# A change to a kernel

A Trainium2 kernel in raw Bass. Each change is traced through the code before it is run; then its result is given, and at the end why.

## The inputs

From the reference program:

~~~python
D_MODEL = 1024
BATCH = 1
SEQ = 1024
DEPTH = 2
GRID_W = 64
CTX_LEN = 256
HEAD_DIM = 64
ATT_WIDTH = D_MODEL // 2
ATT_HEADS = ATT_WIDTH // HEAD_DIM
LRU_WIDTH = D_MODEL // 2
LRU_BLOCKS = 8
LRU_BLOCK = LRU_WIDTH // LRU_BLOCKS
LRU_CONV = 4
LRU_PAD = (2, 1)
LRU_C = 8.0
IN_WIDTH_EVEN = 3 * ATT_WIDTH + 2 * LRU_WIDTH
WIN_ROWS_MAX = 8
WIN_COLS = 16
Q_ROWS = 2
SC_WIDTH = D_MODEL
SC_CONV = 3
SC_PAD = (1, 1)
FFN_HIDDEN = ((8 * D_MODEL + 3 * 256 - 1) // (3 * 256)) * 256
N_EVEN = (DEPTH + 1) // 2
N_ODD = DEPTH // 2
EPS = 1e-6
kernel_name = "hybrid_na_rglru_shortconv_dit"
_drawn_inputs = setup_inputs
def setup_inputs(seed: int = 0) -> dict:
    key = jax.random.key(seed)
    ks = iter(jax.random.split(key, 32))
    D = D_MODEL
    f32 = jnp.float32
    def nrm(shape, s):
        return s * jax.random.normal(next(ks), shape, f32)
    u = jax.random.uniform(next(ks), (N_EVEN, 2, LRU_WIDTH), f32, minval=0.9, maxval=0.999)
    p = u ** (1.0 / LRU_C)
    lam = jnp.log(p) - jnp.log1p(-p)
    return {
        "x": nrm((BATCH, SEQ, D), 1.0),
        "c": nrm((BATCH, D), 1.0),
        "ctx": nrm((BATCH, CTX_LEN, D), 1.0),
        "c_ctx": nrm((D,), 1.0),
        "mod_w": nrm((DEPTH, D, 6 * D), D ** -0.5),
        "mod_b": nrm((DEPTH, 6 * D), 0.02),
        "norm1_g": 1.0 + nrm((DEPTH, D), 0.05),
        "norm2_g": 1.0 + nrm((DEPTH, D), 0.05),
        "ffn_w_gu": nrm((DEPTH, D, 2 * FFN_HIDDEN), D ** -0.5),
        "ffn_w_down": nrm((DEPTH, FFN_HIDDEN, D), FFN_HIDDEN ** -0.5),
        "e_w_in": nrm((N_EVEN, D, IN_WIDTH_EVEN), D ** -0.5),
        "e_w_out": nrm((N_EVEN, ATT_WIDTH + LRU_WIDTH, D), (ATT_WIDTH + LRU_WIDTH) ** -0.5),
        "e_conv_w": nrm((N_EVEN, LRU_CONV, LRU_WIDTH), LRU_CONV ** -0.5),
        "e_conv_b": nrm((N_EVEN, LRU_WIDTH), 0.02),
        "e_lru_wr": nrm((N_EVEN, 2, LRU_BLOCKS, LRU_BLOCK, LRU_BLOCK), LRU_BLOCK ** -0.5),
        "e_lru_br": nrm((N_EVEN, 2, LRU_WIDTH), 0.02),
        "e_lru_wi": nrm((N_EVEN, 2, LRU_BLOCKS, LRU_BLOCK, LRU_BLOCK), LRU_BLOCK ** -0.5),
        "e_lru_bi": nrm((N_EVEN, 2, LRU_WIDTH), 0.02),
        "e_lru_lam": lam,
        "e_rpb": nrm((N_EVEN, ATT_HEADS, 2 * WIN_ROWS_MAX - 1, 2 * WIN_COLS - 1), 0.1),
        "o_w_in": nrm((N_ODD, D, 3 * SC_WIDTH), D ** -0.5),
        "o_conv_w": nrm((N_ODD, SC_CONV, SC_WIDTH), SC_CONV ** -0.5),
        "o_w_out": nrm((N_ODD, SC_WIDTH, D), SC_WIDTH ** -0.5),
        "final_g": 1.0 + nrm((D,), 0.05),
    }
def setup_inputs(seed=0):
    import zlib
    import numpy as np
    out = dict(_drawn_inputs(seed))
    spreads = {}
    factors = {'norm2_g': 2.744, 'e_lru_br': 8.0, 'e_lru_bi': 8.0, 'e_rpb': 8.0}
    for name, (base, spread) in spreads.items():
        noise = np.random.default_rng([zlib.crc32(name.encode()), seed]).standard_normal(out[name].shape)
        drawn = base * np.exp(spread * noise) if base else spread * noise
        out[name] = jnp.asarray(drawn.astype(out[name].dtype))
    for name, factor in factors.items():
        out[name] = (out[name] * factor).astype(out[name].dtype)
    return out
~~~

## The kernel

This version passes the check below. Parts that the changes do not touch are left out, as marked.

~~~python
from contextlib import ExitStack
import concourse.bass as bass
from concourse import mybir
ALU = mybir.AluOpType
ACT = mybir.ActivationFunctionType
AX_X = mybir.AxisListType.X
F32 = mybir.dt.float32
F32R = mybir.dt.float32r
P = 128
EPS = 1e-6
FAR = 1e30
GRID = 64
HALF = 512
UNIT = 1024
# ... lines 15 to 26 left out
def backbone(nc, t):
    x, context, out = t["x"], t["ctx"], t["out"]
    _, SEQ, D = x.shape
    CTX = context.shape[1]
    FT = D // P
    TT = SEQ // P
    CT = CTX // P
    KEYS = CTX + SEQ
    LT = t["e_conv_b"].shape[1] // P
    HID = t["ffn_w_down"].shape[1]
    ROUNDS = HID // (2 * P)
    _, HEADS, NR, NC = t["e_rpb"].shape
    MODS = 6
# ... lines 40 to 42 left out
    with es:
# ... lines 44 to 47 left out
        def at(kb, name, shape, dt=F32):
            with ExitStack() as s:
                if kb:
                    s.enter_context(nc.sbuf_tensor("below_" + name, [P, int(kb * 256)], F32))
                return s.enter_context(nc.sbuf_tensor(name, shape, dt))
        h_spill = nc.dram_tensor("h_spill", (P, FT, SEQ), F32, kind="Internal").ap()
        q_spill = nc.dram_tensor("q_spill", (LT, P, SEQ), F32, kind="Internal").ap()
        k_spill = nc.dram_tensor("k_spill", (LT, P, KEYS), F32, kind="Internal").ap()
# ... lines 56 to 59 left out
        q_raw = at(21, "q_raw", [P, SEQ])
        v_raw = at(25, "v_raw", [P, TT + CT, P])
        y_f = at(32, "y_f", [P, LT, SEQ])
        r_f = at(48, "r_f", [P, LT, SEQ])
        pt_hi0 = at(64, "pt_hi0", [P, 4, 7, P], F32R)
        pt_lo0 = at(78, "pt_lo0", [P, 4, 7, P], F32R)
        low_ctx = at(92, "low_ctx", [P, HEADS * TT])
        low_all = at(92.25, "low_all", [P, HEADS * TT])
        sums = at(92.5, "sums", [P, HEADS * TT])
        inv = at(92.75, "inv", [P, HEADS * TT])
        inv_rows = at(93, "inv_rows", [P, HALF])
        act_hi = keep("act_hi", [P, FT, SEQ], F32R)
        mod_ring = at(0, "mod_ring", [P, 4, UNIT])
        mod_row = at(16, "mod_row", [2, 2, UNIT])
        act_lo = keep("act_lo", [P, FT, SEQ], F32R)
        w_hi4 = keep("w_hi4", [P, 4, UNIT], F32R)
        w_lo4 = keep("w_lo4", [P, 4, UNIT], F32R)
        raw = keep("raw", [P, 2, UNIT])
        ident = keep("ident", [P, P])
        ones = keep("ones", [P, P])
        mod_bias = keep("mod_bias", [P, 2 * MODS, FT])
        mods = keep("mods", [P, 2 * MODS, FT])
# ... lines 82 to 93 left out
        h = at(0, "h", [P, FT, SEQ])
        w_hi2 = at(32, "w_hi2", [P, 2, UNIT], F32R)
        w_lo2 = at(40, "w_lo2", [P, 2, UNIT], F32R)
# ... lines 97 to 104 left out
        far_rows = at(96, "far_rows", [P, HEADS * NR * GRID * GRID // (4 * P)])
        rpb_neg = at(99.75, "rpb_neg", [HEADS * NR, NC])
        hid_hi = at(64, "hid_hi", [P, 2, SEQ], F32R)
        hid_lo = at(72, "hid_lo", [P, 2, SEQ], F32R)
        silu_g = at(80, "silu_g", [P, 2, HALF])
        hid_f = at(84, "hid_f", [P, 2, HALF])
        mod_in_f = at(88, "mod_in_f", [P, 2, UNIT])
        mod_acc_f = at(60, "mod_acc_f", [P, UNIT])
        z_hi = at(64, "z_hi", [P, 2, SEQ], F32R)
        z_lo = at(72, "z_lo", [P, 2, SEQ], F32R)
        cg_sb = at(80, "cg_sb", [P, 2, HALF])
        conv_t = at(84, "conv_t", [P, SEQ])
        z_f = at(88, "z_f", [P, 2, HALF])
        t_pad = at(92, "t_pad", [P, SEQ + 2])
# ... lines 119 to 124 left out
        mod_in_p = [at(kb, f"mod_in_p{j}", [P, UNIT]) for j, kb in enumerate((32, 36, 58, 62))]
        mod_acc_p = at(44, "mod_acc_p", [P, UNIT])
        g_gelu = at(40, "g_gelu", [P, SEQ])
# ... lines 128 to 133 left out
        EDGE = 14 * GRID
        MID = 10 * GRID
        MID0 = EDGE + CTX
        WIDE = MID + CTX
        assert WIDE == 896 and WIDE <= UNIT
        q_st = at(0, "q_st", [P, 2, SEQ], F32R)
        k_hi = at(8, "k_hi", [P, 2, KEYS], F32R)
        k_lo = at(18, "k_lo", [P, 2, KEYS], F32R)
        probs = [at(28 + 3.5 * j, f"probs{j}", [P, WIDE]) for j in range(3)]
        pt_hi = [pt_hi0, at(38.5, "pt_hi1", [P, 4, 7, P], F32R)]
        pt_lo = [pt_lo0, at(52.5, "pt_lo1", [P, 4, 7, P], F32R)]
        bias_t = at(66.5, "bias_t", [P, 2, MID0 + MID])
# ... lines 146 to 155 stand in the diff
        U_F0 = U_O + 2 * FT
        U_S = U_F0 + 6 * ROUNDS
        U_F1 = U_S + 4 * FT
        U_END = U_F1 + 6 * ROUNDS
        s_par, s_ident, s_turn, s_par_t = sem("par_landed"), sem("ident_made"), sem("x_turned"), sem("par_turned")
        s_cond, s_param = sem("cond_ready"), sem("par_placed")
        s_x = [sem(f"x_landed{j}") for j in range(TT + CT)]
        s_xpa, s_xpd = sem("x_placed_by_act"), sem("x_placed_by_dve")
        s_mod = [sem(f"mod_landed{j}") for j in range(4)]
        s_modmm, s_modrow, s_modt, s_modset = sem("mod_summed"), sem("mod_row_ready"), sem("mod_turned"), sem("mod_set")
        s_mu = (sem("mod_unit_landed0"), sem("mod_unit_landed1"))
        s_mp = [sem(f"mod_part_landed{j}") for j in range(4)]
        s_macc, s_mfin, s_mset = sem("mod_unit_added"), sem("mod_totals_ready"), sem("mod_vector_set")
        s_const = sem("constants_ready")
        s_raw = (sem("raw_landed0"), sem("raw_landed1"))
        s_hi, s_split = sem("unit_hi"), sem("unit_split")
# ... lines 172 to 181 left out
        s_rst, s_rin = sem("lru_stored"), sem("lru_reloaded")
        s_v, s_vev = sem("v_done"), sem("v_evacuated")
        s_ylh, s_yll = sem("lru_hi"), sem("lru_lo")
# ... lines 185 to 190 left out
        s_hraw, s_hd, s_hstep = sem("qk_landed"), sem("qk_split"), sem("qk_hi")
        s_sc, s_min, s_exp = sem("scores_done"), sem("min_ready"), sem("probs_ready")
# ... lines 193 to 195 left out
        s_pv, s_moved, s_fold = sem("pv_done"), sem("y_low_part_moved"), sem("y_folded")
        s_yf, s_yh, s_yl = sem("y_scaled"), sem("y_hi"), sem("y_lo")
# ... lines 198 to 209 left out
        NORMS = ([(h, 0, HALF, 0, mods, SH1), (h, 1, HALF, 0, mods, SH1), (ctx_t, 0, CTX, 1, mods_ctx, SH1)]
                 + [(h, a, HALF, 2, mods, SH2) for a in (0, 1)]
                 + [(h, a, HALF, 3, mods, MODS + SH1) for a in (0, 1)]
                 + [(h, a, HALF, 4, mods, MODS + SH2) for a in (0, 1)]
                 + [(h, a, HALF, None, None, None) for a in (0, 1)])
        N_X, N_CTX, N_F0, N_S, N_F1, N_END = 0, 2, 3, 5, 7, 9
        def cols(n):
            a, half, w, *_ = NORMS[n]
            return slice(half * HALF, half * HALF + w)
        SPREAD = (6, 5, 7) + (6,) * 8
        PAR = dict(n1=0, n2=16, nf=32, conv_w=40, conv_b=56, br=60, bi=68, lam=76, short_w=84, c=108)
        def window(b):
            lo = [min(max(r - 4, 0), SEQ // GRID - 8) for r in (2 * b, 2 * b + 1)]
# ... lines 223 to 225 left out
        STEPS = TT * HEADS
        BLOCKS = STEPS // 4
# ... lines 228 to 252 left out
        def used_o(j):
            return s_out, j + 1
# ... lines 255 to 264 left out
        def _(sp):
            w_in, w_out = t["e_w_in"][0], t["e_w_out"][0]
            AW = LT * P
            def load_unit(u, parity, src):
                if not isinstance(u, int) or u >= 2:
                    sp.wait_ge(s_split, u - 1)
                    if not isinstance(u, int):
                        alone(sp)
                dst = raw[:, parity, :]
                if len(src.shape) == 3:
                    dst = dst.rearrange("p (k m) -> p k m", k=src.shape[1])
                sp.dma_start(dst, src).then_inc(s_raw[parity], 16)
# ... lines 277 to 317 left out
            sp.dma_start(inner, rpb_neg[:, 7:23].rearrange("p (a k) -> p a k", a=1).to_broadcast([HEADS * NR, GRID - 15, 16])).then_inc(s_wide, 16)
# ... lines 319 to 359 left out
            def load_bias(head):
                for a in range(2):
                    for lo, r, n in ((0, 1 - a, 14), (MID0 + a * GRID, 3, 8)):
                        sp.dma_start(bias_t[64 * a:64 * a + 64, head % 2, lo:lo + n * GRID].rearrange("p (j c) -> p j c", c=GRID),
                                     rpb_wide[head, r:r + n].rearrange("j c k -> c j k")).then_inc(s_bias[head % 2], 16)
# ... lines 365 to 381 left out
            sp.wait_ge(s_hd, 1)
# ... lines 383 to 388 left out
            for j in range(LT):
                sp.dma_start(r_f[:, j, :], r_spill[j]).then_inc(s_rin, 16)
            for head in range(2, HEADS):
                if head % 2 == 0:
                    sp.wait_ge(s_vp, 2 * (head // 2))
                    load_values(head // 2)
                sp.wait_ge(s_hd, head)
                load_head(head)
                sp.wait_ge(s_min, 8 * (head - 1))
                load_bias(head)
            sp.wait_ge(s_sc, STEPS)
            sp.dma_start(h[:, 0:3, :], h_spill[:, 0:3, :]).then_inc(s_reload[0], 16)
            sp.dma_start(h[:, 3:6, :], h_spill[:, 3:6, :]).then_inc(s_reload[1], 16)
            sp.wait_ge(s_pt, STEPS)
# ... lines 403 to 433 left out
        def _(pool):
# ... lines 435 to 440 left out
            nc.gpsimd.memset(ones[:], 1.0).then_inc(s_ident, 1)
            nc.gpsimd.memset(far_rows[:], FAR).then_inc(s_far, 1)
            pool.wait_ge(s_rpb, 16)
            nc.gpsimd.tensor_scalar(rpb_neg[:], rpb_neg[:], -1.0, None, ALU.mult).then_inc(s_neg, 1)
            pool.sem_inc(s_rfree, 1)
            pool.wait_ge(s_ident, 3)
            def split(u, slot, parity, free=None):
                w_hi, w_lo = w_slot(slot)
                pool.wait_ge(s_raw[parity], 8 * u + (16 - 8 * parity))
                if free is not None:
                    pool.wait_ge(*free)
                nc.gpsimd.tensor_tensor(w_hi, raw[:, parity, :], ones[:, 0:1].to_broadcast([P, UNIT]),
                                        ALU.mult).then_inc(s_hi, 1)
                pool.wait_ge(s_hi, u + 1)
                nc.gpsimd.tensor_tensor(w_lo, raw[:, parity, :], w_hi, ALU.subtract).then_inc(s_split, 1)
            def store_lru(i):
                pool.wait_ge(s_lru, i + 2)
                nc.gpsimd.dma_start(r_spill[i], lru_q[:, 0, 0:SEQ]).then_inc(s_rst, 16)
                pool.wait_ge(s_rst, 16 * (i + 1))
                pool.sem_inc(s_rfree, 1)
            for j in range(4):
                split(j, j, j % 2)
# ... lines 463 to 467 left out
            for i in range(1, LT):
                for j in range(4):
                    split(4 * i + j, j, j % 2, used_p(i - 1, j))
                    if j == 1 and i >= 2:
                        store_lru(i - 2)
            for j in range(4):
                split(U_V + j, j, j % 2, used_p(LT - 1, j))
# ... lines 475 to 484 left out
            def high(dst, src, n):
                return nc.gpsimd.tensor_tensor(dst, src, ones[:, 0:1].to_broadcast([P, n]), ALU.mult)
            def split_head(head, part):
                slot = head % 2
                k_from, q_from = (k_raw0, q_raw0) if head < 2 else (k_raw, q_raw)
                if part == 0:
                    pool.wait_ge(s_hraw, 64 * (head + 1))
                    if head >= 2:
                        pool.wait_ge(s_sc, 8 * (head - 1))
                    high(k_hi[:, slot, :], k_from[:], KEYS).then_inc(s_hstep, 1)
                    high(q_st[:, slot, :], q_from[:], SEQ).then_inc(s_hstep, 1)
                    pool.wait_ge(s_hstep, 3 * head + 2)
                    return
                nc.gpsimd.tensor_tensor(k_lo[:, slot, :], k_from[:], k_hi[:, slot, :], ALU.subtract).then_inc(s_hstep, 1)
                pool.wait_ge(s_hstep, 3 * head + 3)
                nc.gpsimd.tensor_tensor(q_st[64:P, slot, :], q_from[64:P, :], q_st[64:P, slot, :], ALU.subtract).then_inc(s_hd, 1)
                pool.wait_ge(s_hd, head + 1)
            def split_values(pair):
                slot = pair % 2
                pool.wait_ge(s_vraw, 16 * (pair + 1))
                if pair >= 2:
                    pool.wait_ge(s_pv, 4 * (pair - 1))
                own = (slice(0, 64), slice(64, P))
                for hh in range(2):
                    steps.run(nc.gpsimd.tensor_tensor(v_st[hh][:, slot, :, own[hh]], v_raw[:, :, own[hh]],
                                                      ones[:, 0:64].rearrange("p (a c) -> p a c", a=1).to_broadcast([P, V_TILES, 64]), ALU.mult))
                for hh in range(2):
                    nc.gpsimd.tensor_tensor(v_st[hh][:, slot, :, own[1 - hh]], v_raw[:, :, own[hh]],
                                            v_st[hh][:, slot, :, own[hh]], ALU.subtract).then_inc(s_vp, 1)
                pool.wait_ge(s_vp, 2 * (pair + 1))
            def y_scaled(g):
                pool.wait_ge(s_fold, g + 1)
                pool.wait_ge(s_invr, g + 1)
                y = y_f[block_of(g)]
                nc.gpsimd.tensor_tensor(y, y, inv_rows[block_of(g)[0], :], ALU.mult).then_inc(s_yf, 1)
                pool.wait_ge(s_yf, g + 1)
            def y_low(g):
# ... lines 522 to 535 stand in the diff
            for part in range(2):
                split_head(1, part)
            split_values(0)
# ... lines 539 to 566 stand in the diff
                out_weight(j)
            for j in range(6):
                split(U_F0 + j, j, j % 2, used_o(12 + j) if j < 4 else None)
            with pool.Fori(1, ROUNDS) as i:
                for j in range(6):
                    split(6 * i + (U_F0 + j), j, j % 2, used_f(0, i - 1, j))
            for j in range(8):
                split(U_S + j, j % 4, j % 2, used_f(0, ROUNDS - 1, j) if j < 4 else used_s(0, j - 4))
            with pool.Fori(1, FT // 2) as i:
                for j in range(8):
                    split(8 * i + (U_S + j), j % 4, j % 2, used_s(i - 1, j + 4) if j < 4 else used_s(i, j - 4))
            for j in range(6):
                split(U_F1 + j, j, j % 2, used_s(FT // 2 - 1, j + 4) if j < 4 else used_f(0, ROUNDS - 1, j))
            with pool.Fori(1, ROUNDS) as i:
                for j in range(6):
                    split(6 * i + (U_F1 + j), j, j % 2, used_f(1, i - 1, j))
        @block.tensor
        def _(pe):
            def product(dst, w, x_hi, x_lo, first, last):
                w_hi, w_lo = w
                pe.matmul(dst, w_hi, x_hi, start=first, stop=False)
                pe.matmul(dst, w_lo, x_hi, start=False, stop=False)
                return pe.matmul(dst, w_hi, x_lo, start=False, stop=last)
            def columns(dst, slot, a_hi, a_lo, sl, norm=None):
                w_hi, w_lo = w_slot(slot)
                for k in range(FT):
                    if norm is not None:
                        pe.wait_ge(s_norm, 8 * norm + k + 1)
                    w = (w_hi[:, k * P:(k + 1) * P], w_lo[:, k * P:(k + 1) * P])
                    mm = product(dst, w, a_hi[:, k, sl], a_lo[:, k, sl], k == 0, k == FT - 1)
                return mm
            def norm_sum(n):
                pe.wait_ge(s_sum, 8 * (n + 1))
                for j in range(NORMS[n][2] // P):
                    mm = pe.matmul(bank[:, 7, j:j + 1], sumsq[:, j * P:(j + 1) * P], ones[:, 0:1], start=True, stop=True)
                mm.then_inc(s_ss, 1)
            def norm_spread(n):
                pe.wait_ge(s_rstd, n + 1)
                for j in range(NORMS[n][2] // P):
                    mm = pe.matmul(bank[:, SPREAD[n], j * P:(j + 1) * P], ones[:, :], diag[:, j, :], start=True, stop=True)
                mm.then_inc(s_bc, 1)
            def mod_totals(n, acc):
                pe.wait_ge(s_macc, 8 * n + 10)
                for m in range(FT):
                    mm = pe.matmul(bank[:, 7, m:m + 1], acc[:, m * P:(m + 1) * P], ones[:, 0:1], start=True, stop=True)
                mm.then_inc(s_mfin, 1)
            def out_groups(n0, group, norm=None, mod=None):
                for idx in range(16):
                    half, m = divmod(idx, FT)
                    pe.wait_ge(s_hup, n0 + idx + 1)
                    group(half, m, bank[:, 4 + m % 2, :]).then_inc(s_out, 1)
                    if mod is not None and idx == 12:
                        mod_totals(mod, mod_acc_f)
                    if norm is not None and idx == 9:
                        norm_sum(norm)
                    if norm is not None and norm != N_END and idx == 11:
                        norm_spread(norm)
                if norm is not None and norm != N_END:
                    norm_sum(norm + 1)
# ... lines 626 to 632 left out
            for tt in range(TT + CT):
# ... lines 634 to 637 left out
                for f in range(FT):
                    b = 2 * (tt % 2) + f // 4
                    mm = pe.transpose(bank[:, b, (f % 4) * P:(f % 4 + 1) * P], x_in[:, tt, f * P:(f + 1) * P], ident[:])
                    if f % 4 == 3:
                        mm.then_inc(s_turn, 1)
# ... lines 643 to 646 left out
            for u in range(2 * FT):
                c, k = divmod(u, FT)
                pe.wait_ge(s_mod[k % 4], c * 32 + 16 * (k // 4 + 1))
                for a in range(2):
                    mm = pe.matmul(bank[0:2, 2 * c + a, :], cond[:, k, :], mod_ring[:, k % 4, a * HALF:(a + 1) * HALF],
                                   start=(k == 0), stop=(k == FT - 1))
                mm.then_inc(s_modmm, 1)
# ... lines 654 to 657 left out
            for c in range(2):
# ... lines 659 to 661 left out
                for m in range(FT):
                    mm = pe.transpose(bank[:, 4, 2 * (c * FT + m):2 * (c * FT + m) + 2], mod_row[:, c, m * P:(m + 1) * P],
                                      ident[0:2, 0:2])
                mm.then_inc(s_modt, 1)
            pe.wait_ge(s_modset, 2 * 2)
            def project_in(i):
                for g, (unit, part) in enumerate(GROUPS):
                    if part == 0:
                        pe.wait_ge(s_split, 4 * i + unit + 1)
                    pe.wait_ge(s_projev, 10 * i + g + 1)
                    if part == 2:
                        mm = columns(bank[:, g % 5, 0:CTX], unit, ctx_hi, ctx_lo, slice(0, CTX), N_CTX)
                    else:
                        mm = columns(bank[:, g % 5, :], unit, act_hi, act_lo, slice(part * HALF, (part + 1) * HALF), part)
                    mm.then_inc(s_proj, 1)
# ... lines 677 to 694 left out
            for n, tt in enumerate(V_ORDER):
                if n >= 4:
                    pe.wait_ge(s_vev, n - 3)
                a_hi, a_lo, c0 = (act_hi, act_lo, tt * P) if tt < TT else (ctx_hi, ctx_lo, (tt - TT) * P)
                for k in range(FT):
                    if n == 0 and k % 2 == 0:
                        pe.wait_ge(s_split, U_V + k // 2 + 1)
                    w_hi, w_lo = w_slot(k // 2)
                    sl = slice((k % 2) * HALF, (k % 2 + 1) * HALF)
                    mm = product(bank[:, n % 4, :], (a_hi[:, k, c0:c0 + P], a_lo[:, k, c0:c0 + P]),
                                 w_hi[:, sl], w_lo[:, sl], k == 0, k == FT - 1)
                mm.then_inc(s_v, 1)
# ... lines 707 to 710 left out
            def scores(s):
                hd, b = divmod(s, TT)
                k0, wide = window(b)
                if b == 0:
                    pe.wait_ge(s_hd, hd + 1)
                if s:
                    pe.wait_ge(s_min, s)
# ... lines 718 to 722 left out
                for dst, src, n in parts:
                    out_ = bank_f[:, dst:dst + n]
                    pe.matmul(out_, q, k_hi[:, hd % 2, src:src + n], start=True, stop=False)
                    mm = pe.matmul(out_, q, k_lo[:, hd % 2, src:src + n], start=False, stop=True)
                mm.then_inc(s_sc, 1)
            def turn_probs(s):
# ... lines 729 to 734 left out
                for n in sorted(tiles):
                    mm = pe.transpose(bank[:, 2 + 2 * (s % 2) + n // 4, n % 4 * P:(n % 4 + 1) * P], p[:, tiles[n]:tiles[n] + P], ident[:])
                mm.then_inc(s_pt, 1)
            def inverse_spread(g):
# ... lines 739 to 741 left out
                for j in range(4):
                    mm = pe.transpose(bank[:, 7, j * P:(j + 1) * P], inv[:, 4 * g + j:4 * g + j + 1].to_broadcast([P, P]), ident[:])
                mm.then_inc(s_spread, 1)
            def values(g, part):
                hd, buf, every = g // 2, g % 2, spans(g % 2)
                if part == 0:
                    pe.wait_ge(s_ptl, 4 * g + 4)
                    if g % 4 == 0:
                        pe.wait_ge(s_vp, 2 * (g // 4 + 1))
                    if g:
                        pe.wait_ge(s_fold, g)
                for n in range(3 * part, min(3 * part + 3, len(every))):
                    to, tile, i0, i1 = every[n]
                    w, out_ = v_st[hd % 2][:, hd // 2 % 2, tile, :], bank[:, 6, i0 * P:i1 * P]
                    pe.matmul(out_, w, pt_hi[buf][:, i0:i1, to, :], start=n == 0, stop=False)
# ... lines 757 to 762 stand in the diff
                if j >= 5 and j % 4 == 1:
                    inverse_spread((j - 5) // 4)
                if j >= 6 and j % 4 != 1:
# ... lines 766 to 790 stand in the diff
                    half, tile = divmod(q, 2)
                    pe.wait_ge(s_hidf, 4 * i + (q0 + q + 1))
                    for a in range(2):
                        if half == 0:
                            pe.wait_ge(s_split, 6 * i + (u0 + 2 * tile + a + 1))
                        columns(bank[:, 2 * tile + a, :], 2 * tile + a, act_hi, act_lo,
                                slice(half * HALF, (half + 1) * HALF), norm_in + half).then_inc(s_gu, 1)
                        if first and q == 0 and a == 0:
                            norm_spread(norm_in + 1)
                def down(half, m, dst):
                    if m == 0:
                        pe.wait_ge(s_split, 6 * i + (u0 + 6))
                        pe.wait_ge(s_hid, 4 * i + (q0 + 2 * half + 2))
                    sl = slice(half * HALF, (half + 1) * HALF)
                    for k in range(2):
                        w_hi, w_lo = w_slot(4 + k)
                        w = (w_hi[:, m * P:(m + 1) * P], w_lo[:, m * P:(m + 1) * P])
                        mm = product(dst, w, hid_hi[:, k, sl], hid_lo[:, k, sl], k == 0, k == 1)
                    return mm
                out_groups(16 * i + OUT_F[layer], down, norm_out, mod)
            ffn_round(0, 0, U_F0, N_F0, mod=LT, first=True)
            with pe.Fori(1, MODS) as i:
                ffn_round(0, i, U_F0, N_F0, mod=i + LT)
            with pe.Fori(MODS, ROUNDS - 1) as i:
                ffn_round(0, i, U_F0, N_F0)
            ffn_round(0, ROUNDS - 1, U_F0, N_F0, N_S)
            def short_round(i, norm_out=None, first=False):
                for tile in range(2):
                    n = 4 * i + 2 * tile
                    for g, (unit, half) in enumerate(((0, 0), (1, 0), (0, 1), (1, 1), (2, 0), (2, 1))):
                        if half == 0:
                            pe.wait_ge(s_split, 8 * i + (U_S + 3 * tile + unit + 1))
# ... lines 823 to 828 left out
                        columns(bank[:, g % 4, :], (3 * tile + unit) % 4, act_hi, act_lo,
                                slice(half * HALF, (half + 1) * HALF), N_S + half).then_inc(s_sg, 1)
                        if first and tile == 0 and g == 0:
                            norm_spread(N_S + 1)
                def down(half, m, dst):
                    if m == 0:
                        pe.wait_ge(s_split, 8 * i + (U_S + 8))
                        pe.wait_ge(s_z, 4 * i + half + 3)
                    sl = slice(half * HALF, (half + 1) * HALF)
                    for k in range(2):
                        w_hi, w_lo = w_slot(2 + k)
                        w = (w_hi[:, m * P:(m + 1) * P], w_lo[:, m * P:(m + 1) * P])
                        mm = product(dst, w, z_hi[:, k, sl], z_lo[:, k, sl], k == 0, k == 1)
                    return mm
                out_groups(16 * i + OUT_S, down, norm_out)
# ... lines 844 to 855 left out
            for tt in range(TT):
# ... lines 857 to 863 left out
                for f in range(FT):
                    b = 2 * (tt % 2) + f // 4
                    mm = pe.matmul(bank[:, b, (f % 4) * P:(f % 4 + 1) * P], h[:, f, tt * P:(tt + 1) * P], gain_diag[:, f, :],
                                   start=True, stop=True)
                    if f % 4 == 3:
                        mm.then_inc(s_fturn, 1)
# ... lines 870 to 872 left out
        def _(act):
            def square(n, f, ready=None):
                src, half, w, *_ = NORMS[n]
                if ready is not None:
# ... lines 877 to 884 left out
            def modulate(n, f):
                _, half, w, gain, shift, which = NORMS[n]
                act.wait_ge(s_scal, 8 * n + f + 1)
                dst = (ctx_hi if n == N_CTX else act_hi)[:, f, cols(n)]
                nc.scalar.activation(dst, scaled[:, (8 * n + f) % 3, 0:w], ACT.Identity, bias=shift[:, which, f:f + 1]).then_inc(s_nhi, 1)
# ... lines 890 to 915 left out
            for tt in range(TT + CT):
                dst = h[:, 0:4, tt * P:(tt + 1) * P] if tt < TT else ctx_t[:, 0:4, (tt - TT) * P:(tt - TT + 1) * P]
                act.wait_ge(s_turn, 2 * tt + 1)
                nc.scalar.copy(dst, bank[:, 2 * (tt % 2), :].rearrange("p (f c) -> p f c", c=P)).then_inc(s_xpa, 1)
# ... lines 920 to 927 left out
            for c in range(2):
                act.wait_ge(s_modmm, 4 + FT * (c + 1))
                for a in range(2):
                    nc.scalar.copy(mod_row[:, c, a * HALF:(a + 1) * HALF], bank[0:2, 2 * c + a, :]).then_inc(s_modrow, 1)
# ... lines 932 to 939 left out
            for i in range(LT):
# ... lines 941 to 943 left out
                for g, (unit, part) in enumerate(GROUPS[:8]):
                    out_of(g)
                    w = CTX if part == 2 else HALF
                    if unit == 0:
                        dst = 2 if part == 2 else CTX + 5 + part * HALF
                        nc.scalar.copy(x_pad[:, dst:dst + w], bank[:, g % 5, 0:w]).then_inc(s_projev, 1)
# ... lines 950 to 952 left out
                    o = 2 * (unit - 1) + part
                    nc.scalar.activation(qk_out[:, o, 0:w], bank[:, g % 5, 0:w], ACT.Copy,
                                         scale=-(64 ** -0.5) if unit == 1 else 1.0).then_inc(s_projev, 1)
                    act.wait_ge(s_projev, 10 * i + (5 + g + 1))
                    at0 = 0 if part == 2 else (CTX if unit == 2 else 0) + part * HALF
                    dst = (q_spill if unit == 1 else k_spill)[i, :, at0:at0 + w]
                    act.dma_start(dst, qk_out[:, o, 0:w]).then_inc(s_qk, 16)
# ... lines 960 to 982 left out
            for n, tt in enumerate(V_ORDER):
# ... lines 984 to 986 left out
                nc.scalar.copy(v_tok[:, n % 5, :], bank[:, n % 4, :]).then_inc(s_vev, 1)
                act.wait_ge(s_vev, n + 1)
                act.dma_start(v_spill[:, tt, :], v_tok[:, n % 5, :]).then_inc(s_vst[n % 5], 16)
            def exps(s):
                w = width(s) + CTX
                act.wait_ge(s_min, s + 1)
                nc.scalar.activation(probs[s % 3][:, 0:w], probs[s % 3][:, 0:w], ACT.Exp, bias=low_all[:, s:s + 1], scale=-1.0,
                                     accum_out=sums[:, s:s + 1]).then_inc(s_exp, 1)
            def turned_high(s):
# ... lines 996 to 1000 left out
                if i == 0 and g >= 2:
                    act.wait_ge(s_pv, g - 1)
                act.wait_ge(s_pt, s + 1)
                o = (2 + 2 * (s % 2)) * HALF
                nc.scalar.copy(pt_hi[g % 2][:, i, 0:n, :], bank_f[:, o:o + n * P].rearrange("p (c n) -> p c n", n=P)).then_inc(s_pth, 1)
            def inverse_rows(g):
                rows = block_of(g)[0]
                act.wait_ge(s_spread, g + 1)
                if g:
                    act.wait_ge(s_yf, g)
                nc.scalar.copy(inv_rows[rows, :], bank[rows, 7, :]).then_inc(s_invr, 1)
            def y_high(g):
                act.wait_ge(s_yf, g + 1)
                nc.scalar.copy(act_hi[block_of(g)], y_f[block_of(g)]).then_inc(s_yh, 1)
# ... lines 1015 to 1023 stand in the diff
                    low_part_moved(j // 4 - 2)
                if j >= 6 and j % 4 == 2 and j < STEPS + 6:
                    inverse_rows((j - 6) // 4)
                if j >= 11 and j % 4 == 3:
                    y_high((j - 11) // 4)
            act.wait_ge(s_const, 4)
            norm_pair(N_F0, 0)
            def ffn_round(layer, i):
                q0 = 4 * ROUNDS * layer
                for q in range(4):
                    half, tile = divmod(q, 2)
                    act.wait_ge(s_gu, 8 * i + (2 * q0 + 2 * q + 1))
# ... lines 1036 to 1038 left out
                    nc.scalar.copy(hid_hi[:, tile, half * HALF:(half + 1) * HALF], hid_f[:, q % 2, :]).then_inc(s_hidh, 1)
# ... lines 1040 to 1044 left out
            def short_round(i):
                for tile in range(2):
                    n = 4 * i + 2 * tile
                    for half in range(2):
                        act.wait_ge(s_sg, 12 * i + (6 * tile + 2 * half + 1))
                        nc.scalar.copy(cg_sb[:, half, :], bank[:, 2 * half, :]).then_inc(s_cg, 1)
                    for half in range(2):
                        act.wait_ge(s_zf, n + half + 3)
                        nc.scalar.copy(z_hi[:, tile, half * HALF:(half + 1) * HALF], z_f[:, half, :]).then_inc(s_zh, 1)
# ... lines 1054 to 1069 left out
        def _(dve):
# ... lines 1071 to 1082 left out
            def inverse_rms(n):
# ... lines 1084 to 1091 left out
                for j in range(w):
                    last = V.tensor_scalar(diag[:, j, :], ident[:], std[:, 1, j:j + 1], None, ALU.mult)
                last.then_inc(s_rstd, 1)
            def scale(n, f):
# ... lines 1096 to 1099 left out
                V.scalar_tensor_tensor(out=scaled[:, (8 * n + f) % 3, 0:w], in0=src[:, f, cols(n)], scalar=gains[:, gain, f:f + 1],
                                       in1=bank[:, SPREAD[n], 0:w], op0=ALU.mult, op1=ALU.mult).then_inc(s_scal, 1)
            def low(n, f):
                _, _, w, _, shift, which = NORMS[n]
                dve.wait_ge(s_nhi, 8 * n + f + 1)
                a_hi, a_lo = (ctx_hi, ctx_lo) if n == N_CTX else (act_hi, act_lo)
                V.scalar_tensor_tensor(out=a_lo[:, f, cols(n)], in0=scaled[:, (8 * n + f) % 3, 0:w], scalar=shift[:, which, f:f + 1],
                                       in1=a_hi[:, f, cols(n)], op0=ALU.add, op1=ALU.subtract).then_inc(s_norm, 1)
            def apply_norm(n, between=lambda f: None):
                scale(n, 0)
                scale(n, 1)
                for f in range(FT):
                    low(n, f)
                    if f + 2 < FT:
                        scale(n, f + 2)
                    between(f)
            def update(n0, idx, gate):
# ... lines 1117 to 1123 stand in the diff
                if k == 0:
                    dve.wait_ge(s_mfin, n + 1)
                    ins = V.tensor_scalar(acc[:], ring[:, 0, :], cond[:, 0, 0:1], None, ALU.mult)
                else:
                    dve.wait_ge(s_macc, 8 * n + (k + 2))
                    ins = V.scalar_tensor_tensor(out=acc[:], in0=ring[:, k % 2, :], scalar=cond[:, k, 0:1], in1=acc[:],
                                                 op0=ALU.mult, op1=ALU.add)
                ins.then_inc(s_macc, 1)
            def mod_set(n, row):
                dve.wait_ge(s_mfin, n + 2)
                V.tensor_tensor(mods[:, bass.ds(row, 1), :].rearrange("p a f -> p (a f)"), bank[:, 7, 0:FT],
                                mod_bias[:, bass.ds(row, 1), :].rearrange("p a f -> p (a f)"), ALU.add).then_inc(s_mset, 1)
            def set_gains(*sets):
                for k, src, which, g in sets:
                    last = V.scalar_tensor_tensor(out=gains[:, k, :], in0=src[:, which, :], scalar=1.0, in1=par[:, g:g + FT],
                                                  op0=ALU.add, op1=ALU.mult)
                last.then_inc(s_const, 1)
            def last_updates(n0, gate, n):
                for f in range(FT):
                    if n == N_F0 and f in (0, 3, 6):
                        dve.wait_ge(s_reload[f // 3], 16)
                    update(n0, f, gate)
# ... lines 1146 to 1148 left out
                update(n0, FT, gate)
                update(n0, FT + 1, gate)
                inverse_rms(n)
                update(n0, FT + 2, gate)
                add_squares(n + 1, 0)
                add_squares(n + 1, 1)
                def between(f):
                    if f + 3 < FT:
                        update(n0, FT + f + 3, gate)
# ... lines 1158 to 1173 left out
            for tt in range(TT + CT):
                dst = h[:, 4:8, tt * P:(tt + 1) * P] if tt < TT else ctx_t[:, 4:8, (tt - TT) * P:(tt - TT + 1) * P]
                dve.wait_ge(s_turn, 2 * tt + 2)
                V.tensor_copy(dst, bank[:, 2 * (tt % 2) + 1, :].rearrange("p (f c) -> p f c", c=P)).then_inc(s_xpd, 1)
            dve.wait_ge(s_param, 2)
            lam = par[:, PAR["lam"]:PAR["lam"] + 8]
            steps.run(V.tensor_scalar(sp_t[:, 2, :], lam, -1.0, None, ALU.mult))
            V.tensor_tensor(sp_t[:, 0, :], sp_t[:, 2, :], lam, ALU.max).then_inc(s_const, 1)
            steps.run(V.tensor_scalar(half_b[:], par[:, PAR["br"]:PAR["br"] + 16], 0.5, None, ALU.mult))
# ... lines 1183 to 1186 left out
            for c in range(2):
                dve.wait_ge(s_modt, c + 1)
                summed = bank[:, 4, 2 * c * FT:2 * (c + 1) * FT].rearrange("p (m j) -> p m j", j=2)
                for j, dst in enumerate((mods, mods_ctx)):
                    V.tensor_tensor(dst[:, c, :], summed[:, :, j], mod_bias[:, c, :], ALU.add).then_inc(s_modset, 1)
            dve.wait_ge(s_modset, 2 * 2)
            set_gains((0, mods, SC1, PAR["n1"]), (1, mods_ctx, SC1, PAR["n1"]))
# ... lines 1194 to 1200 left out
            steps.run(V.tensor_tensor(y, e, y, ALU.mult))
            steps.run(V.tensor_tensor(y2, y, y, ALU.mult))
            steps.run(V.tensor_scalar(acc, y2, 1.0 / 17, 1.0 / 15, ALU.mult, ALU.add))
            for k in (13, 11, 9, 7, 5, 3, 1):
                steps.run(V.tensor_tensor(acc, acc, y2, ALU.mult))
                steps.run(V.tensor_scalar(acc, acc, 1.0 / k, None, ALU.add))
            steps.run(V.tensor_tensor(acc, acc, y, ALU.mult))
            steps.run(V.tensor_scalar(sp_t[:, 2, :], sp_t[:, 2, :], 0.0, 2.0, ALU.max, ALU.mult))
            steps.run(V.scalar_tensor_tensor(out=sp2[:], in0=acc, scalar=4.0, in1=sp_t[:, 2, :], op0=ALU.mult, op1=ALU.add))
            V.tensor_scalar(sp4[:], sp2[:], -2.0, None, ALU.mult).then_inc(s_const, 1)
# ... lines 1211 to 1235 left out
            def recur(i):
# ... lines 1237 to 1256 left out
                V.scalar_tensor_tensor(out=lru_q[:, 0, 0:SEQ], in0=lru_i[:, 0, 0:SEQ], scalar=0.5, in1=g_gelu[:],
                                       op0=ALU.mult, op1=ALU.mult).then_inc(s_lru, 1)
# ... lines 1259 to 1271 left out
            def logits(s):
# ... lines 1273 to 1291 left out
                V.tensor_tensor_reduce(out=probs[s % 3][:, 0:w], in0=bank_f[:, 0:w], in1=bias_t[:, hd % 2, at0:at0 + w],
                                       scale=1.0, scalar=far, op0=ALU.add, op1=ALU.min,
                                       accum_out=low_all[:, s:s + 1]).then_inc(s_min, 1)
# ... lines 1295 to 1297 left out
            def turned_low(s):
# ... lines 1299 to 1302 left out
                V.tensor_tensor(pt_lo[g % 2][:, i, 0:n, :], bank_f[:, o:o + n * P].rearrange("p (c n) -> p c n", n=P),
                                pt_hi[g % 2][:, i, 0:n, :], ALU.subtract).then_inc(s_ptl, 1)
# ... lines 1305 to 1318 left out
            def hidden(layer, i, mod=None):
                q0 = 4 * ROUNDS * layer
                for q in range(4):
# ... lines 1322 to 1324 left out
                    V.tensor_tensor(hid_f[:, q % 2, :], silu_g[:, q % 2, :], bank[:, 2 * tile + 1, :], ALU.mult).then_inc(s_hidf, 1)
                    dve.wait_ge(s_hidh, 4 * i + (q0 + q + 1))
                    sl = slice(half * HALF, (half + 1) * HALF)
                    V.tensor_tensor(hid_lo[:, tile, sl], hid_f[:, q % 2, :], hid_hi[:, tile, sl], ALU.subtract).then_inc(s_hid, 1)
# ... lines 1329 to 1354 left out
            def short(i):
                for tile in range(2):
                    n, g = 4 * i + 2 * tile, 12 * i + 6 * tile
                    for half in range(2):
                        dve.wait_ge(s_cg, n + half + 1)
                        dve.wait_ge(s_sg, g + (2 * half + 2))
                        V.tensor_tensor(t_pad[:, 1 + half * HALF:1 + (half + 1) * HALF], cg_sb[:, half, :],
                                        bank[:, 2 * half + 1, :], ALU.mult).then_inc(s_t, 1)
# ... lines 1363 to 1370 left out
                    for half in range(2):
                        sl = slice(half * HALF, (half + 1) * HALF)
                        dve.wait_ge(s_sg, g + (5 + half))
                        V.tensor_tensor(z_f[:, half, :], conv_t[:, sl], bank[:, half, :], ALU.mult).then_inc(s_zf, 1)
                        dve.wait_ge(s_zh, n + half + 1)
                        V.tensor_tensor(z_lo[:, tile, sl], z_f[:, half, :], z_hi[:, tile, sl], ALU.subtract).then_inc(s_z, 1)
# ... lines 1377 to 1390 left out
            for tt in range(TT):
# ... lines 1392 to 1394 left out
                V.tensor_scalar(fin_rows[:, tt % 2, HALF:D], bank[:, 2 * (tt % 2) + 1, :], fin_scale[:, tt:tt + 1], None,
                                ALU.mult).then_inc(s_frd, 1)
# ... lines 1397 to 1413 left out
~~~

## The check

Each version is built for the chip and then run in the instruction-level simulator with its race detector on. The run must end, and the outputs must be finite and agree with the reference within bounds. A version can fail by a data race, a semaphore race, a deadlock, NaN or inf, wrong values, a read of memory that it has not written, or a refusal by the build. The simulator fills memory that was never written with NaN and refuses most reads of bytes that still belong to an earlier tile.

## Change 1, to the kernel above

~~~diff
--- before.py
+++ after.py
@@ -146,10 +146,14 @@
         v_st = [at(80.5, "v_even", [P, 2, TT + CT, P], F32R), at(90.5, "v_odd", [P, 2, TT + CT, P], F32R)]
         k_raw0 = at(85.5, "k_raw0", [P, KEYS])
         q_raw0 = at(95.5, "q_raw0", [P, SEQ])
+        o_hi = [at(81, "o_hi0", [P, UNIT], F32R), at(68, "o_hi1", [P, UNIT], F32R)]
+        o_lo0 = at(91, "o_lo0", [P, UNIT], F32R)
         bank = es.enter_context(nc.psum_tensor("bank", [P, 8, HALF], F32))
         bank_f = bank[:, :, :].rearrange("p b n -> p (b n)")
         def w_slot(s):
             return (w_hi4[:, s, :], w_lo4[:, s, :]) if s < 4 else (w_hi2[:, s - 4, :], w_lo2[:, s - 4, :])
+        def out_slot(j):
+            return (o_hi[0][:], o_lo0[:]) if j == 0 else (o_hi[1][:], w_lo4[:, 1, :]) if j == 1 else w_slot(j % 4)
         U_P = 0
         U_V = U_P + 4 * LT
         U_O = U_V + 4
@@ -522,14 +526,29 @@
                 pool.wait_ge(s_yh, g + 1)
                 nc.gpsimd.tensor_tensor(act_lo[block_of(g)], y_f[block_of(g)], act_hi[block_of(g)], ALU.subtract).then_inc(s_yl, 1)
                 pool.wait_ge(s_yl, g + 1)
-            def split_lru(j):
-                high(act_hi[:, LT + j, :], r_f[:, j, :], SEQ).then_inc(s_ylh, 1)
+            def lru_low(j):
                 pool.wait_ge(s_ylh, j + 1)
                 nc.gpsimd.tensor_tensor(act_lo[:, LT + j, :], r_f[:, j, :], act_hi[:, LT + j, :], ALU.subtract).then_inc(s_yll, 1)
                 pool.wait_ge(s_yll, j + 1)
             def out_weight(j):
-                free = (s_pv, BLOCKS - 1) if j < 3 else (s_yf, BLOCKS) if j == 3 else used_o(j - 4)
-                split(U_O + j, j % 4, j % 2, free)
+                w_hi, w_lo = out_slot(j)
+                pool.wait_ge(s_raw[j % 2], 8 * (U_O + j) + (16 - 8 * (j % 2)))
+                if j < 6:
+                    pool.wait_ge(*((s_pv, 3 * BLOCKS // 4), (s_min, STEPS - TT), (s_pv, BLOCKS - 1), (s_yf, BLOCKS),
+                                   (s_pv, BLOCKS - 1), used_o(1))[j])
+                else:
+                    pool.wait_ge(*used_o(j - 4))
+                nc.gpsimd.tensor_tensor(w_hi, raw[:, j % 2, :], ones[:, 0:1].to_broadcast([P, UNIT]),
+                                        ALU.mult).then_inc(s_hi, 1)
+                pool.wait_ge(s_hi, U_O + j + 1)
+                if j != 1:
+                    out_weight_low(j)
+            def out_weight_low(j):
+                w_hi, w_lo = out_slot(j)
+                if j == 1:
+                    pool.wait_ge(s_pv, BLOCKS - 1)
+                nc.gpsimd.tensor_tensor(w_lo, raw[:, j % 2, :], w_hi, ALU.subtract).then_inc(s_split, 1)
+                pool.wait_ge(s_split, U_O + j + 1)
             preset_bias()
             for part in range(2):
                 split_head(0, part)
@@ -539,28 +558,25 @@
             for head in range(2, HEADS):
                 y_scaled(2 * head - 4)
                 split_head(head, 0)
+                split_head(head, 1)
                 y_low(2 * head - 4)
-                split_head(head, 1)
                 y_scaled(2 * head - 3)
                 if head % 2 == 0:
                     split_values(head // 2)
-                if head == HEADS - 1:
-                    pool.wait_ge(s_rin, 16 * LT)
-                    split_lru(0)
                 y_low(2 * head - 3)
-            split_lru(1)
+            lru_low(0)
+            out_weight(0)
             y_scaled(BLOCKS - 4)
-            split_lru(2)
+            lru_low(1)
             y_low(BLOCKS - 4)
-            split_lru(3)
+            lru_low(2)
             y_scaled(BLOCKS - 3)
+            lru_low(3)
             y_low(BLOCKS - 3)
-            out_weight(0)
-            pool.wait_ge(s_split, U_O + 1)
+            out_weight(1)
             y_scaled(BLOCKS - 2)
-            out_weight(1)
-            pool.wait_ge(s_split, U_O + 2)
             y_low(BLOCKS - 2)
+            out_weight_low(1)
             y_scaled(BLOCKS - 1)
             y_low(BLOCKS - 1)
             for j in range(2, 2 * FT):
@@ -757,6 +773,18 @@
                     mm = pe.matmul(out_, w, pt_lo[buf][:, i0:i1, to, :], start=False, stop=n == len(every) - 1)
                 if part == 2:
                     mm.then_inc(s_pv, 1)
+            def project_out(half, m, dst, ks=None):
+                unit = half * FT + m
+                w_hi, w_lo = out_slot(unit)
+                pe.wait_ge(s_split, U_O + unit + 1)
+                sl = slice(half * HALF, (half + 1) * HALF)
+                order = (*range(LT, FT), *range(LT))
+                for k in order if ks is None else ks:
+                    if unit < 2 and k == 0:
+                        pe.wait_ge(s_yl, BLOCKS)
+                    w = (w_hi[:, k * P:(k + 1) * P], w_lo[:, k * P:(k + 1) * P])
+                    mm = product(dst, w, act_hi[:, k, sl], act_lo[:, k, sl], k == LT, k == LT - 1)
+                return mm
             for j in range(-2, STEPS + 5):
                 if 0 <= j < STEPS:
                     turn_probs(j)
@@ -766,25 +794,15 @@
                     values((j - 6) // 4, (j - 6) % 4)
                 if j + 2 < STEPS:
                     scores(j + 2)
-            pe.wait_ge(s_yll, LT)
-            def project_out(half, m, dst):
-                def part(m, dst, ks):
-                    unit = half * FT + m
-                    w_hi, w_lo = w_slot(unit % 4)
-                    pe.wait_ge(s_split, U_O + unit + 1)
-                    sl = slice(half * HALF, (half + 1) * HALF)
-                    for k in ks:
-                        w = (w_hi[:, k * P:(k + 1) * P], w_lo[:, k * P:(k + 1) * P])
-                        mm = product(dst, w, act_hi[:, k, sl], act_lo[:, k, sl], k == LT, k == LT - 1)
-                    return mm
-                if half == 0 and m == 0:
-                    for early in range(2):
-                        part(early, bank[:, 4 + early, :], range(LT, FT))
-                    pe.wait_ge(s_yl, BLOCKS)
-                if half or m >= 2:
-                    part(m, dst, range(LT, FT))
-                return part(m, dst, range(LT))
-            out_groups(0, project_out, N_F0)
+                if j == STEPS:
+                    pe.wait_ge(s_yll, LT)
+                    pe.wait_ge(s_min, STEPS)
+                    project_out(0, 0, bank[:, 0, :], range(LT, FT))
+            project_out(0, 1, bank[:, 1, :], range(LT, FT))
+            def out_group(half, m, dst):
+                early = half == 0 and m < 2
+                return project_out(half, m, bank[:, m, :] if early else dst, range(LT) if early else None)
+            out_groups(0, out_group, N_F0)
             def ffn_round(layer, i, u0, norm_in, norm_out=None, mod=None, first=False):
                 q0 = 4 * ROUNDS * layer
                 for q in range(4):
@@ -1015,9 +1033,16 @@
             def low_part_moved(g):
                 act.wait_ge(s_pv, g + 1)
                 nc.scalar.copy(y_f[block_of(g)], bank[block_of(g + 2)[0], 6, :]).then_inc(s_moved, 1)
+            def lru_high(j):
+                if j == 0:
+                    act.wait_ge(s_rin, 16 * LT)
+                    act.wait_ge(s_hd, HEADS)
+                nc.scalar.copy(act_hi[:, LT + j, :], r_f[:, j, :]).then_inc(s_ylh, 1)
             for j in range(-1, STEPS + 8):
                 if j + 1 < STEPS:
                     exps(j + 1)
+                if STEPS - 7 <= j < STEPS - 3:
+                    lru_high(j - STEPS + 7)
                 if 0 <= j < STEPS:
                     turned_high(j)
                 if j >= 8 and j % 4 == 0 and j < STEPS + 8:
@@ -1117,7 +1142,8 @@
                 half, m = divmod(idx, FT)
                 dve.wait_ge(s_out, n0 + idx + 1)
                 dst = h[:, m, half * HALF:(half + 1) * HALF]
-                V.scalar_tensor_tensor(out=dst, in0=bank[:, 4 + m % 2, :], scalar=mods[:, gate, m:m + 1], in1=dst,
+                from_ = idx if isinstance(n0, int) and n0 == 0 and idx < 2 else 4 + m % 2
+                V.scalar_tensor_tensor(out=dst, in0=bank[:, from_, :], scalar=mods[:, gate, m:m + 1], in1=dst,
                                        op0=ALU.mult, op1=ALU.add).then_inc(s_hup, 1)
             def mod_unit(n, k, ring, acc):
                 dve.wait_ge(s_mu[k % 2], 64 * (n - LT) + 16 * (k // 2 + 1))
~~~

### Trace

1. Hunks in order.
 - Allocation: adds `o_hi0` at 81, `o_lo0` at 91, `o_hi1` at 68 (4 KiB each), and `out_slot`.
 - Pool helpers: `split_lru` becomes `lru_low`. `out_weight` gets per-unit waits, with a separate `out_weight_low`.
 - Pool order: `split_head(head, 1)` moves ahead of `y_low`. The LRU lows and units 0 and 1 are interleaved with the y work.
 - PE helper: `project_out` is redefined with `ks`.
 - PE loop: at `j == STEPS` the upper half of unit 0 goes to bank 0. After the loop, unit 1 goes to bank 1.
 - ACT: `lru_high` runs at j = 57..60.
 - DVE: `update` reads bank `idx` for the first two groups.

2. Constants: TT=8, HEADS=8, LT=4, FT=8, so STEPS=64, BLOCKS=16 and U_O=16+4=20. EDGE=896, MID=640, MID0=1152. One `bias_t` slot is 1792·4 = 7 KiB, so slot 0 is 66.5..73.5. One `v_st` slot is 5 KiB: `v_even` slot 0 is 80.5..85.5 and `v_odd` slot 0 is 90.5..95.5. All new tensors end at or below 95, under the 100.5 already taken by `v_odd`, so space is not at stake.

3. Is `o_hi0`/`o_lo0` written while PE still reads values? Slot 0 last holds pair 2, heads 4 and 5, groups 8..11. `out_weight(0)` waits `(s_pv, 3 * BLOCKS // 4)` = 12, after group 11. Pair 3 uses slot 1. The low part follows on Pool behind the same wait. Closed.

4. Is `o_hi1` written over a live bias? 68..72 lies in slot 0, read last by head 6, steps 48..55. The wait is `s_min >= STEPS - TT` = 56. `load_bias(7)` writes slot 1. Closed.

5. The early tensors at 32, 48, 64 and 78 fit a base where `act_hi` occupies 0..32, `act_lo` 32..64, `w_hi4` 64..80 and `w_lo4` 80..96. Then `y_f` and `r_f` lie exactly under the `act_lo` halves, `pt_hi0` is 64..78 and `pt_lo0` 78..92. Unit 1's low half, `w_lo4` slot 1 (84..88), lies in `pt_lo0`, last read by group 14. `out_weight_low(1)` waits `(s_pv, BLOCKS - 1)` = 15. Units 2 and 4 wait 15 as well. Unit 3 overlaps `inv_rows` and waits `s_yf` 16. Unit 5 rewrites slot 1 after `used_o(1)`, which is `s_out >= 2`. Unit 6 waits `used_o(2)`, matching slot 2. All owners are finished.

6. `lru_high` writes `act_hi[:, 4..7]`, KiB 16..32, over `q_raw` (21..25) and `v_raw` (25..30). Is a raw head still being read? ACT waits `s_hd >= 8`, the last increment of `split_head(7, 1)`. Before it, Pool ran `split_values(3)` at head 6 and waited `s_vp` 8, and `k_lo` was waited through `s_hstep`. SP loads no later head. `r_f` is covered by `s_rin >= 64`, and `lru_low(j)` overwrites it in place only after `s_ylh >= j + 1`. Ordered.

7. Banks 0 and 1: scores use at most 896 columns, both banks. PE waits `s_min >= 64` at j=64, so the last DVE read is past. Transposes use banks 2..5, values 6, spreads 7. The Trainium skill states that `first_mm` clears bits over the output's own bank and quadrants; here the open group in bank 0 shares neither with `values(15)` in bank 6. `k == LT` starts and `k == LT - 1` stops in both split and whole order. The skill also requires two engines to stay off one bank and quadrant. DVE reads bank 0 only after `s_out >= 1`, while PE is then in bank 1 and next in 4. Later FFN writes to bank 0 follow the `s_hup` waits of groups 2 and 3, which cover updates 0 and 1.

8. Bank 4 for group 2: the last attention reader there is the odd step's `turned_low` on DVE. `values(15, 0)` waited `s_ptl >= 64`, and that follows the ACT high copy. Closed. The `n0 == 0` test in `update` selects the out projection's first two groups; the FFN loops pass their own offsets, and register offsets fail `isinstance`.

9. Does PE at j=64 hang on `s_yll >= 4`? Pool needs `lru_low(3)`, which follows `y_scaled(13)`: `s_fold` 14 and `s_invr` 14. PE issued `values(13, 2)` at j=60 and `inverse_spread(13)` at j=57; `values(14, 0)` at j=62 already required fold 14. `y_low(12)` needs ACT `y_high(12)` at j=59, and `lru_high(3)` is ACT j=60. None needs PE past j=64. Closed for PE.

10. ACT against Pool: `inverse_rows(13)` at ACT j=58 waits `s_yf` 13, that is `y_scaled(12)`, which now sits behind `lru_low(0)` and `out_weight(0)`. `lru_low(0)` needs ACT j=57, earlier. `out_weight(0)` needs `s_pv` 12 (PE j=52) and `s_raw[0]` for unit 20.

11. Who loads unit 20, and when? If SP issued it only after `sp.wait_ge(s_pt, STEPS)`, then `turn_probs(63)` needs `exps(63)` at ACT j=62, past the stall at j=58: a cycle. The old order put `out_weight(0)` after `y_low(13)`, where no such cycle could form. The printed head loop of SP has no `load_unit`. The deciding lines, before `s_rin` or after the `s_pt` wait, are left out. What is printed is that `load_unit(20)` itself requires only `s_split >= 19`, and raw is free from the V units on, so an early prefetch fits. This remains a risk, not a finding.

12. Unit 1: its raw half must live until `out_weight_low(1)`. Loading unit 22 goes to parity 0, and unit 23 waits `s_split >= 22`, which is this low's own increment. `s_hi` still rises in unit order. `project_out(0, 1)` needs `s_split` 22, after `y_low(14)`, `s_yh` 15 at ACT j=67; PE has by then issued all of `values(15)`. No cycle.

13. `wait_ge(s_yl, BLOCKS)` is taken at `k == 0` for units 0 and 1, before any read of `act_hi[:, 0:4]`; later units follow on PE. The LRU half is covered by `s_yll >= 4`. The FFN tensor `mod_in_f` (88..96) crosses `o_lo0`. Its loads are unprinted; its use belongs to the FFN rounds.

14. The moved `y_low` reads only `y_f` and `act_hi` of its own group, with `s_yh` awaited. The ACT Copy from F32 into F32R has the same form as `y_high`.

15. No printed line yields a race or wrong value. The riskiest new access is `lru_high` over the raw heads, closed by `act.wait_ge(s_hd, HEADS)`. The remaining doubt is step 11's unseen load of unit 20, which would be a deadlock. The forecast is a pass.

Verdict before the run: it passes the check (chance of passing: 75 in 100).

### Result

The version passed the check.

## Why change 1 passed

A near version failed with a data race:

~~~text
RaceCondition: Single-core race (core 0)
READ(act_hi) without proper synchronization with prior op WRITE(act_hi) which is Activation instruction #435, but this READ is only synchronized with Activation instructions through #434.
Prior Instruction I-11332 : ACT Activation wait:S[scaled_ready]>=31 out=[dt.float32r@act_hi_set+6144:[[8192, 128], [1, 512]]] in=[dt.float32@scaled_set:[[1536, 128], [1, 512]], dt.float32@mods_set+30:[[96, 128], [1, 1]], 1, 0] func=ActivationFunctionType.Identity  update:S[normed_hi]++1
[cut]
~~~

From that version to this one:

~~~diff
--- before.py
+++ after.py
@@ -804,5 +804,4 @@
                 return project_out(half, m, bank[:, m, :] if early else dst, range(LT) if early else None)
             out_groups(0, out_group, N_F0)
-            out_groups(0, project_out, N_F0)
             def ffn_round(layer, i, u0, norm_in, norm_out=None, mod=None, first=False):
                 q0 = 4 * ROUNDS * layer
~~~

The place that could break most easily is the reuse of `act_hi` while `out_groups` is still running. In one call, groups 0 to 7 read columns 0 to 511 and groups 8 to 15 read the other half. `norm_spread` for `N_F0` is issued at `idx == 11`, after every left-half read; the Trainium skill states that matmuls start and complete in program order. `modulate` may then overwrite the left half. The right half waits for the spread in `ffn_round`. The wait lines in `scale` are left out.

The near version kept `out_groups(0, project_out, N_F0)` after the new call, which returns to the left half. Its `s_hup` waits run from 1 to 16, and the first call has already waited for 16. Its `s_split` and `s_yl` levels are also met, so none of these orders it after the normalisation.

The message fits. Offset 6144 is tile 6, columns 0 to 511; `scaled_ready`>=31 is 8·3+6+1, so norm 3, `N_F0`. The reader is not named; likely it is the second call's tile 6, as `order` begins 4, 5, 6. The rule, from the message and code: a wait for a level that the same engine has already waited for, on a semaphore not lowered since, orders nothing new. Here only one call remains, `out_groups(0, out_group, N_F0)`.

On a chip. No chip run of this version is shown, and a pass in the simulator leaves that open.

The trace in hindsight. The forecast was right. Steps 3 to 10 decided it: they match each new write over older bytes with the wait that frees them, and step 7 clears banks 0 and 1. Recounted, one clause is false: step 7 says the open group in bank 0 shares neither bank nor quadrants with `values(15)`, but both write all 128 partitions and so share all four quadrants. The different banks alone keep them apart, so the step's conclusion stands. Step 11 rested on left-out lines, the load of unit 20; the run ended, which settles that doubted deadlock. Step 13 left the loads into `mod_in_f` over `o_lo0` to unprinted lines; the run reported no race there. Step 5's layout was partly inferred from left-out allocations. The trace did not examine the normalisation's overwrite of `act_hi` against the output projection's reads, which is where the near version failed.

To carry over. When a call that issues a group of matmuls is replaced, check that the old call is gone: a repeat with the same absolute semaphore levels finds its waits already met and can read buffers the next stage is overwriting.
